# A change to a kernel

A Trainium2 kernel in raw Bass. Each change is traced through the code before it is run; then its result is given, and at the end why.

## The inputs

From the reference program:

~~~python
D_MODEL = 2048
BATCH = 1
SEQ = 256
DEPTH = 1
MIX_WIDTH = D_MODEL
GDN_WIDTH = MIX_WIDTH // 2
GDN_HEAD_DIM = 128
GDN_HEADS = GDN_WIDTH // GDN_HEAD_DIM
GDN_CHUNK = 64
CONV_WIDTH = 4
RG_WIDTH = MIX_WIDTH - GDN_WIDTH
RG_BLOCKS = 8
RG_BLOCK_DIM = RG_WIDTH // RG_BLOCKS
LRU_C = 8.0
N_GROUPS = 4
EXPERTS_PER_GROUP = 8
N_EXPERTS = N_GROUPS * EXPERTS_PER_GROUP
TOP_K = 2
EXPERT_FF = D_MODEL // 4
NORM_EPS = 1e-6
IN_COLS = 4 * GDN_WIDTH + 2 * GDN_HEADS + 2 * RG_WIDTH
kernel_name = "hymba_gdn_rglru_hmoe_block"
~~~

The reference program's inputs, by name, type and shape:

~~~text
x: float32 [1, 256, 2048]
norm_mix_w: float32 [1, 2048]
w_in: float32 [1, 2048, 6160]
gdn_conv_w: float32 [1, 4, 3072]
gdn_a_log: float32 [1, 8]
gdn_dt_bias: float32 [1, 8]
gdn_norm_w: float32 [1, 128]
rg_conv_w: float32 [1, 4, 1024]
rg_conv_b: float32 [1, 1024]
rg_w_rgate: float32 [1, 8, 128, 128]
rg_b_rgate: float32 [1, 1024]
rg_w_igate: float32 [1, 8, 128, 128]
rg_b_igate: float32 [1, 1024]
rg_lambda: float32 [1, 1024]
rg_norm_w: float32 [1, 1024]
w_out: float32 [1, 2048, 2048]
norm_ffn_w: float32 [1, 2048]
router_w_group: float32 [1, 2048, 4]
router_b_group: float32 [1, 4]
router_w_expert: float32 [1, 2048, 32]
router_b_expert: float32 [1, 32]
expert_w1: float32 [1, 32, 2048, 512]
expert_w3: float32 [1, 32, 2048, 512]
expert_w2: float32 [1, 32, 512, 2048]
norm_final_w: float32 [2048]
~~~

## The kernel

This version passes the check below. Parts that the changes do not touch are left out, as marked.

~~~python
from contextlib import ExitStack
import numpy as np
import concourse.bass as bass
from concourse import mybir
F32 = mybir.dt.float32
F32R = mybir.dt.float32r
I32 = mybir.dt.int32
BF16 = mybir.dt.bfloat16
U32 = mybir.dt.uint32
ALU = mybir.AluOpType
ACT = mybir.ActivationFunctionType
AX = mybir.AxisListType
P = 128
D = 2048
T = 256
NT = T // P
KD = D // P
NH = 8
HD = 128
TAPS = 4
GW = NH * HD
NG = 4
EG = 8
NE = NG * EG
FF = 512
FC = FF // P
SLOTS = 64
PIECE = 2048
RING = 3
COMB = (6, 7, 0, 1)
WOUT = [(n, c) for n in range(4) for c in (0, 2)] + [(n, c) for n in range(4) for c in (1, 3)]
LEVELS = 7
EPS = 1e-6
# ... lines 34 to 36 left out
HD2 = D // 2
# ... lines 38 to 42 left out
C_ID = 0
C_BIG = C_ID + P
C_LV = C_BIG + P
C_TRI = C_LV + LEVELS * P
C_ONE = C_TRI + P
C_IO = C_ONE + P
C_GRP = C_IO + SLOTS + 1
C_SEL = C_GRP + NE
C_END = C_SEL + 16
# ... lines 52 to 56 left out
Q_LAM = 19
Q_RGN = 20
Q_NG = 21
Q_OFF = 23
Q_BETA = 24
NQ = 26
def constants():
    c = np.zeros((P, C_END), np.float32)
    j, i = np.meshgrid(np.arange(P), np.arange(P), indexing="ij")
# ... lines 66 to 69 left out
        c[:, C_LV + l * P:C_LV + (l + 1) * P] = (j // (2 * b) == i // (2 * b)) & (j // b % 2 == 0) & (i // b % 2 == 1)
    c[:, C_TRI:C_TRI + P] = j < i
# ... lines 72 to 78 stand in the diff
        self.eng, self.sem, self.base, self.n = eng, sem, 0, 0
    def __call__(self, ins):
# ... lines 81 to 98 left out
def build(nc, ins, out, slots=SLOTS):
    (x, norm_mix_w, w_in, gdn_conv_w, gdn_a_log, gdn_dt_bias, gdn_norm_w, rg_conv_w, rg_conv_b, rg_w_rgate,
     rg_b_rgate, rg_w_igate, rg_b_igate, rg_lambda, rg_norm_w, w_out, norm_ffn_w, router_w_group,
     router_b_group, router_w_expert, router_b_expert, expert_w1, expert_w3, expert_w2, norm_final_w, const) = ins
    with ExitStack() as ctx:
        def sb(name, shape, dt=F32):
            return ctx.enter_context(nc.sbuf_tensor(name, shape, dt))
        def sem(name):
            return ctx.enter_context(nc.semaphore(name))
        bank = [ctx.enter_context(nc.psum_tensor(f"bank{i}", [P, 512], F32)) for i in range(8)]
        with ExitStack() as rounded:
            def sbr(name, shape):
                return rounded.enter_context(nc.sbuf_tensor(name, shape, F32R))
            parts = sbr("act_parts", [P, 2, KD, T])
            wparts = sbr("w_parts", [P, RING, 2, PIECE])
            sbr("ew5_r", [P, 4096])
            fw_r = sbr("fw_r", [P, 6 * 2048])
# ... lines 116 to 122 left out
        hT = sb("hT", [P, KD, T])
        mixT = sb("mixT", [P, KD, T])
        cst = sb("cst", [P, C_END])
# ... lines 126 to 130 left out
            def take(self, *dims):
                n = int(np.prod(dims))
                a = self.ap[:, self.at:self.at + n]
                self.at += n
                assert self.at <= self.size, (self.at, self.size)
                if len(dims) == 1:
                    return a
                names = "abcd"[:len(dims)]
                return a.rearrange(f"p ({' '.join(names)}) -> p {' '.join(names)}", **dict(zip(names, dims)))
        raw = fw[:, 0:RING * PIECE].rearrange("p (s n) -> p s n", s=RING)
# ... lines 141 to 170 left out
        prm = R6.take(NQ, NH)
# ... lines 172 to 174 left out
        mixw = sb("mixw", [P, KD])
        ffnw = sb("ffnw", [P, KD])
        sums = sb("sums", [P, NT, 4])
        k1 = sb("k1", [P, NT])
        wk = sb("wk", [P, NT])
        cqc = sb("cqc", [P, NT])
        rk = sb("rk", [P, NT])
        sdk = sb("sdk", [P, NT])
        oss = sb("oss", [P, NT])
        fr = sb("fr", [P, NT])
        fi = sb("fi", [P, NT])
# ... lines 186 to 204 stand in the diff
        px = fw_r[:, 6144:8192].rearrange("p (q k t) -> p q k t", q=2, k=4)
        wfin = fw[:, 0:D]
        ahead = [fw[:, 6144:8192], spare[:, :]]
        rw = cst[:, C_BIG:C_BIG + KD * 36].rearrange("p (k n) -> p k n", k=KD)
        rb = cst[:, C_BIG + KD * 36:C_BIG + KD * 36 + 36]
        R4 = Region(misc[:, D:], 640)
# ... lines 211 to 218 left out
        slot = R4.take(NT, NE + 2)
# ... lines 220 to 236 left out
        R5r = Region(parts[:, 0].rearrange("p a b -> p (a b)"), 4096)
        R5r.at = R5.at - NT * 2 * 3 * SLOTS
# ... lines 239 to 242 left out
        xT = hT[:, :, :]
        junk2 = fw[:, D:2 * D]
        junk3 = cst[:, C_BIG + KD * 36 + 36:C_BIG + KD * 36 + 548]
        ident = cst[:, C_ID:C_ID + P]
# ... lines 247 to 253 stand in the diff
        s_high = sem("s_high")
        s_restD = sem("s_restD")
        s_hH = sem("s_hH")
        s_hL = sem("s_hL")
# ... lines 258 to 264 left out
        s_init = sem("s_init")
        s_vecT = sem("s_vecT")
# ... lines 267 to 278 stand in the diff
        s_prm = sem("s_prm")
        s_proj = sem("s_proj")
# ... lines 281 to 283 left out
        s_evac = sem("s_evac")
        s_rx = sem("s_rx")
# ... lines 286 to 292 stand in the diff
        s_rgmm = sem("s_rgmm")
        s_ri = sem("s_ri")
# ... lines 295 to 317 left out
        s_r1m = sem("s_r1m")
        s_r1 = sem("s_r1")
# ... lines 320 to 326 stand in the diff
        s_yrt = sem("s_yrt")
        s_yr = sem("s_yr")
# ... lines 329 to 331 left out
        s_ph = sem("s_ph")
        s_k1 = sem("s_k1")
# ... lines 334 to 340 stand in the diff
        s_rw = sem("s_rw")
        s_hss = sem("s_hss")
# ... lines 343 to 352 left out
        s_x3 = sem("s_x3")
        s_h2l = sem("s_h2l")
# ... lines 355 to 361 stand in the diff
        s_gex = sem("s_gex")
        s_route = sem("s_route")
# ... lines 364 to 373 left out
        s_placeT = sem("s_placeT")
        s_comb = sem("s_comb")
# ... lines 376 to 382 stand in the diff
        s_g = sem("s_g")
        s_Y = sem("s_Y")
# ... lines 385 to 391 left out
        w_in_v = w_in[0].rearrange("(k p) n -> p k n", p=P)
        BLOCK_COL = [0, GW, 2 * GW, 3 * GW, 4 * GW + 2 * NH, 5 * GW + 2 * NH]
        x_v = x[0].rearrange("(t p) d -> p t d", p=P)
        w_out_v = w_out[0].rearrange("(k p) n -> p k n", p=P)
        out_v = out[0].rearrange("(t p) d -> p t d", p=P)
# ... lines 397 to 420 stand in the diff
                sp.dma_start(raw[:, b % RING].rearrange("p (k n) -> p k n", k=KD),
                             w_in_v[:, :, bass.ds(h * P + BLOCK_COL[b], P)]).then_inc(s_win[b % RING], 16)
            def load_rg(h):
                sp.dma_start(rgw[:, 0, :], rg_w_rgate[0, h]).then_inc(s_rgw, 16)
                sp.dma_start(rgw[:, 1, :], rg_w_igate[0, h]).then_inc(s_rgw, 16)
            for b in range(6):
# ... lines 427 to 437 stand in the diff
            with sp.Fori(1, NH) as h:
                for b in range(6):
# ... lines 440 to 446 left out
            for m, (n, c) in enumerate(WOUT):
                slot_free(NH * 6 + m)
                sp.dma_start(raw[:, m % RING].rearrange("p (k n) -> p k n", k=4),
                             w_out_v[:, c * 4:c * 4 + 4, n * 512:(n + 1) * 512]).then_inc(s_win[m % RING], 16)
                if m == RING - 1:
                    sp.wait_ge(s_prm, 1)
                    sp.dma_start(x2, x_v).then_inc(s_x2r, 16)
                    sp.dma_start(ffnp[:, :], norm_ffn_w[0].rearrange("(p k) -> p k", k=KD)).then_inc(s_ffnp, 16)
                if m == 10:
# ... lines 456 to 459 left out
                    sp.dma_start(rb[:, 0:NG], router_b_group.broadcast_to([P, NG])).then_inc(s_rw, 16)
                    sp.dma_start(rb[:, NG:], router_b_expert.broadcast_to([P, NE])).then_inc(s_rw, 16)
# ... lines 462 to 473 left out
            sp.dma_start(ahead[0], expert_piece(AHEAD, 0)[:, 0:D]).then_inc(s_ahead, 16)
            sp.wait_ge(s_mix, 2 * NH)
            sp.dma_start(ahead[1], expert_piece(AHEAD, 0)[:, D:D + 1024]).then_inc(s_ahead, 16)
# ... lines 477 to 511 left out
            sp.dma_start(wfin, norm_final_w.rearrange("(a d) -> a d", a=1).broadcast_to([P, D])).then_inc(s_wfin, 16)
# ... lines 513 to 518 left out
        def _(pe):
            def mm(o, l, r, start, stop):
# ... lines 521 to 546 stand in the diff
                for b in range(6):
                    o = bank[b % 2][:, 0:T]
                    wait_piece(h * 6 + b)
                    if b >= 2 or not isinstance(h, int):
# ... lines 551 to 556 stand in the diff
                        if k == KD - 1:
                            l.then_inc(s_proj, 1)
                        yield
            def keys(h):
                pe.wait_ge(s_silu, h * 3 + 2)
                mm(bank[5][:, :], cq[:, 1, 0:P], cq[:, 0:2, :].rearrange("p b i -> p (b i)"), True, True)
                mm(bank[4][:, 0:T], cq[:, 1, P:T], cq[:, 0:2, P:T], True, True).then_inc(s_kk, 1)
# ... lines 564 to 575 left out
            def gates(h):
# ... lines 577 to 580 left out
                mm(bank[6][:, T:], rgw[:, 1, :], xc, True, True).then_inc(s_rgmm, 1)
# ... lines 582 to 586 left out
            def square_sums(h):
                pe.wait_ge(s_sqy, h + 1)
                mm(bank[6][:, 0:T], ones, sqy, True, True).then_inc(s_ssy, 1)
            def heads(h, fill, last_done, nxt):
# ... lines 591 to 621 left out
                mm(bank[5][:, 0:P], tt[:, 1, 0, :], vt[:, 0, :], True, True).then_inc(s_y0m, 1)
                fill(4)
                pe.wait_ge(s_y0, h + 1)
                mm(bank[5][:, P:2 * P], A[:, 1, 1, :], yv[:, 0, :], True, True).then_inc(s_r1m, 1)
                pe.wait_ge(s_w, h + 1)
                mm(bank[7][:, 0:P], A[:, 0, 0, :], yv[:, 0, :], True, True)
                mm(bank[7][:, P:T], A[:, 0, 1, :], yv[:, 0, :], False, False)
                fill(4)
                pe.wait_ge(s_r1, h + 1)
                mm(bank[5][:, 2 * P:3 * P], tt[:, 1, 1, :], yv[:, 1, :], True, True).then_inc(s_y1m, 1)
                fill(4)
# ... lines 633 to 648 stand in the diff
                steps = project(i)
                def fill(n):
                    for _ in range(n):
                        next(steps, None)
                heads(i - 1, fill, not first, i)
                keys(i)
                for _ in steps:
# ... lines 656 to 684 left out
            steps = early()
# ... lines 686 to 790 left out
            def gate_slots():
                for pair in range(2):
                    at = pair * 4
# ... lines 794 to 921 left out
                    combine(pe.snap(r * NQUAD + (NQUAD - 1)), 1, t)
# ... lines 923 to 944 stand in the diff
                    act.wait_ge(s_proj, g - RING + 1)
# ... lines 946 to 961 stand in the diff
                if b == 3:
                    act.activation(thz, src, ACT.Tanh, scale=0.5)
                act.activation((th[:, 0], th[:, 1], th[:, 2], zr, xr, gg)[b], src, ACT.Copy).then_inc(s_evac, 1)
            def tanh_half(h, b):
                act.wait_ge(s_conv, h * 3 + b + 1)
                act.activation(th[:, b], cq[:, b], ACT.Tanh, scale=0.5).then_inc(s_th, 1)
            def squares(h):
                act.wait_ge(s_silu, h * 3 + 2)
                act.activation(sq, cq[:, 0, :], ACT.Square).then_inc(s_sq2, 1)
# ... lines 971 to 980 left out
            def roots(h):
# ... lines 982 to 986 left out
                act.activation(sqy, bank[6][:, 0:T], ACT.Sqrt, bias=eps_c[:, 0:1]).then_inc(s_yrt, 1)
# ... lines 988 to 998 left out
            def gates(h):
                act.wait_ge(s_rgmm, h + 1)
                act.wait_ge(s_ph, h + 1)
                act.activation(lru[:, 0], bank[6][:, 0:T], ACT.Tanh, scale=0.5, bias=ph_bias(0)).then_inc(s_ri, 1)
                act.activation(lru[:, 1], bank[6][:, T:], ACT.Tanh, scale=0.5, bias=ph_bias(1)).then_inc(s_ri, 1)
            def gelu_square(h):
                act.wait_ge(s_evac, h * 6 + 6)
                act.activation(gl2, gg, ACT.Square, scale=GELU_C ** 0.5).then_inc(s_gsq, 1)
            def factors(h):
# ... lines 1008 to 1010 left out
                act.activation(lru[:, 5], lru[:, 2], ACT.Tanh).then_inc(s_a, 1)
                act.wait_ge(s_gv, h + 1)
                act.activation(gl2, gl2, ACT.Tanh, scale=GELU_S).then_inc(s_gth, 1)
            def key_norms(h):
                act.wait_ge(s_k1, h + 1)
                act.activation(sdk[:, :], k1[:, :], ACT.Sqrt).then_inc(s_sdk, 1)
                act.wait_ge(s_m2, h + 1)
                act.activation(lru[:, 4], lru[:, 5], ACT.Sqrt, scale=-1.0).then_inc(s_mu, 1)
            def y_square(h):
                act.wait_ge(s_y, h + 1)
                act.activation(sqy, yb, ACT.Square, scale=0.5 * QSCALE).then_inc(s_sqy, 1)
            def heads(h, between):
                between(0)
                for lv in range(1, LEVELS):
                    act.wait_ge(s_P, h * (LEVELS - 1) + lv)
                    act.activation(pm, bank[3][:, T:].rearrange("p (t i) -> p t i", t=NT), ACT.Copy).then_inc(s_Pc, 1)
                    between(lv)
                act.wait_ge(s_y0m, h + 1)
                act.activation(yv[:, 0, :], bank[5][:, 0:P], ACT.Copy).then_inc(s_y0, 1)
                between(LEVELS)
                act.wait_ge(s_y1m, h + 1)
                act.activation(yv[:, 2, :], bank[5][:, 2 * P:3 * P], ACT.Copy).then_inc(s_y1, 1)
# ... lines 1033 to 1044 stand in the diff
            gelu_square(0)
            gates(0)
            PER = 2
            def body(i, first):
                h = i - 1
                def between(n):
                    if n == 0:
                        high(h * 6 + 8, 2, h * 2 + 3, (0,))
                    elif n == 1:
# ... lines 1054 to 1095 left out
            act.activation(px[:, 0], mixT[:, 0:4, :], ACT.Copy).then_inc(s_mixH, 1)
# ... lines 1097 to 1144 left out
            def row_squares(n, t):
                act.activation(junk3, x2[:, t, n * 512:(n + 1) * 512], ACT.Square,
                               accum_out=sums[:, t, n:n + 1]).then_inc(s_sums, 1)
# ... lines 1148 to 1175 left out
            for t in range(NT):
                act.activation(le[:, t, 0:NG], lg[:, t, 0:NG], ACT.Exp, bias=gts[:, t, 0:1],
                               accum_out=gts[:, t, 1:2])
# ... lines 1179 to 1183 left out
            def gate_slots(n):
                act.wait_ge(s_gsm, n + 1)
                for side in range(2):
                    rows = slice(side * 64, side * 64 + SLOTS)
# ... lines 1188 to 1191 left out
            def gathered(n, banks):
                for g in (1, 3, 5, 7):
                    act.wait_ge(s_xg, n * 8 + g + 1)
                    for c in range(2):
                        l = act.activation(xT[:, 2 * g + c, :], bank[banks[g]][:, c * T:(c + 1) * T], ACT.Copy,
                                           scale=ffnp[:, 2 * g + c:2 * g + c + 1])
                    l.then_inc(s_xeA, 1)
            def quad(n, last):
                for j in range(QUAD):
# ... lines 1201 to 1204 left out
                    act.activation(hs, bank[2][:, :], ACT.Copy, scale=gs[:, j:j + 1]).then_inc(s_hs, 1)
                    act.wait_ge(s_HT, e + 1)
                    act.activation(eth, bank[3][:, :].rearrange("p (k i) -> p k i", k=FC)[:, :, 0:SLOTS],
                                   ACT.Tanh, scale=0.5).then_inc(s_eth, 1)
# ... lines 1209 to 1218 left out
                    for i in range(2):
# ... lines 1220 to 1223 left out
                        for side in range(2):
                            act.activation(y_hi[side * 64:side * 64 + 64, side ^ (j % 2), i * 512:(i + 1) * 512],
                                           bank[4 + i][side * 64:side * 64 + 64, :], ACT.Copy).then_inc(s_yeA, 1)
# ... lines 1227 to 1233 left out
            for t in range(NT):
                act.wait_ge(s_add[t], rounds * (4 * NP))
                link(act.activation(junk2, x2[:, t], ACT.Square, accum_out=stat[:, t:t + 1]))
                act.activation(stat[:, 2 + t:3 + t], stat[:, t:t + 1], ACT.Sqrt, scale=1.0 / D,
                               bias=eps_c[:, 0:1]).then_inc(s_frt, 1)
        @block.vector
        def _(dve):
            link = Link(dve, l_dve)
            V = nc.vector
            def log1p(out_, u, tmp, x2_, r_):
                link(V.tensor_scalar(tmp, u, 2.0, None, ALU.add))
                link(V.reciprocal(r_, tmp))
                link(V.tensor_tensor(tmp, u, r_, ALU.mult))
                link(V.tensor_tensor(x2_, tmp, tmp, ALU.mult))
                link(V.tensor_scalar(r_, x2_, 2.0 / 15, None, ALU.mult))
                for c in (13, 11, 9, 7, 5, 3):
# ... lines 1250 to 1309 stand in the diff
                    if s == 0:
                        if q == "rx":
                            i = V.tensor_scalar(o, src, pc[:, Q_RGC + j:Q_RGC + j + 1], pc[:, Q_CB:Q_CB + 1],
                                                ALU.mult, ALU.add)
# ... lines 1314 to 1316 left out
                    else:
                        w = pc[:, Q_RGC + j:Q_RGC + j + 1] if q == "rx" else pc[:, j * 3 + q:j * 3 + q + 1]
                        i = V.scalar_tensor_tensor(o[:, s:], src[:, 0:T - s], w, o[:, s:], ALU.mult, ALU.add)
# ... lines 1320 to 1327 left out
            def conv(h, b):
                dve.wait_ge(s_evac, h * 6 + b + 1)
                conv_taps(h, cq[:, b], th[:, b], b, s_conv)
            def silu(h, b):
                dve.wait_ge(s_th, h * 3 + b + 1)
                V.scalar_tensor_tensor(cq[:, b], th[:, b], 1.0, cq[:, b], ALU.add, ALU.mult).then_inc(s_silu, 1)
# ... lines 1334 to 1338 left out
            def head_params(h):
                V.tensor_copy(ph[:, :], prm[:, :, h]).then_inc(s_ph, 1)
                dve.wait_ge(s_ph, h + 1)
            def gates(h):
                dve.wait_ge(s_gsq, h + 1)
                V.scalar_tensor_tensor(gl2, gl2, 1.0, gg, ALU.add, ALU.mult).then_inc(s_gv, 1)
                dve.wait_ge(s_ri, h * 2 + 2)
                V.tensor_scalar(lru[:, 2], lru[:, 0], 1.0, ph[:, Q_LAM:Q_LAM + 1], ALU.add, ALU.mult).then_inc(s_la, 1)
            def factors(h):
# ... lines 1348 to 1350 left out
                V.scalar_tensor_tensor(lru[:, 5], lru[:, 4], 1.0, lru[:, 5], ALU.add, ALU.mult).then_inc(s_m2, 1)
# ... lines 1352 to 1363 left out
            def finish(h, rgn):
# ... lines 1365 to 1368 left out
                V.reciprocal(sqy, sqy).then_inc(s_yr, 1)
# ... lines 1370 to 1372 left out
            def system(h):
# ... lines 1374 to 1378 left out
                V.scalar_tensor_tensor(A[:, :, 2, :], bank[4][:, 0:T].rearrange("p (b i) -> p b i", b=2), wk[:, 1:2],
                                       Dk[:, 2:3, :].broadcast_to([P, 2, P]), ALU.mult, ALU.mult).then_inc(s_aa, 1)
# ... lines 1381 to 1384 left out
                V.tensor_tensor(tt[:, 1], idb_, atm[:, 0], ALU.subtract).then_inc(s_X, 1)
# ... lines 1386 to 1391 left out
            def query_norms(h):
                dve.wait_ge(s_ssm, h + 1)
                V.tensor_scalar(cqc[:, :], bank[4][:, T + NT:T + 2 * NT], 4.0 * HD * EPS, 16.0 * HD * EPS * EPS,
                                ALU.mult, ALU.add).then_inc(s_w, 1)
                dve.wait_ge(s_w, h + 1)
            def heads(h, between):
                LU = LEVELS - 1
                between(0)
                for lv in range(1, LEVELS):
                    dve.wait_ge(s_U, h * LU + lv)
                    u = bank[2][:, :].rearrange("p (b t i) -> p b t i", b=2, t=NT)
                    if lv < LU - 1:
                        V.tensor_tensor(tt[:, 0], tt[:, 0], u[:, 0], ALU.subtract).then_inc(s_T, 1)
# ... lines 1405 to 1407 left out
                    elif lv == LU - 1:
                        V.tensor_tensor(tt, tt, u, ALU.subtract).then_inc(s_T, 1)
                    else:
                        dve.wait_ge(s_T, h * LU + LU)
                        V.tensor_tensor(tt[:, 1], tt[:, 1], u[:, 1], ALU.subtract).then_inc(s_X, 1)
# ... lines 1413 to 1415 left out
                V.tensor_tensor(yv[:, 1, :], vt[:, 1, :], bank[5][:, P:2 * P], ALU.subtract).then_inc(s_r1, 1)
                between(LEVELS)
            def recur(h):
                link(V.scalar_tensor_tensor(lru[:, 1], lru[:, 1], 1.0, xc, ALU.add, ALU.mult))
                dve.wait_ge(s_mu, h + 1)
                link(V.scalar_tensor_tensor(lru[:, 2], lru[:, 1], 0.5, lru[:, 4], ALU.mult, ALU.mult))
# ... lines 1422 to 1445 stand in the diff
            norm_sums(0)
            head_params(0)
            system(0)
            def body(i, first):
                h = i - 1
                def between(n):
                    if n == 0:
                        gates(h)
                    elif n == 1:
# ... lines 1455 to 1493 left out
            V.tensor_tensor(px[:, 1], mixT[:, 0:4, :], px[:, 0], ALU.subtract).then_inc(s_mixL, 1)
# ... lines 1495 to 1584 left out
            at = {}
# ... lines 1586 to 1723 left out
            def quad(n, q, first, last):
                b3 = bank[3][:, :].rearrange("p (k i) -> p k i", k=FC)
                for j in range(QUAD):
# ... lines 1727 to 1747 left out
                    for i in range(2):
                        for side in range(2):
                            half = side ^ (j % 2)
                            rows, cols = slice(side * 64, side * 64 + 64), slice(i * 512, (i + 1) * 512)
# ... lines 1752 to 1775 left out
        def _(pool):
# ... lines 1777 to 1822 left out
~~~

## The check

Each version is built for the chip and then run in the instruction-level simulator with its race detector on. The run must end, and the outputs must be finite and agree with the reference within bounds. A version can fail by a data race, a semaphore race, a deadlock, NaN or inf, wrong values, a read of memory that it has not written, or a refusal by the build. The simulator fills memory that was never written with NaN and refuses most reads of bytes that still belong to an earlier tile.

## Change 1, to the kernel above

~~~diff
--- before.py
+++ after.py
@@ -72,7 +72,7 @@
     c[:, C_ONE:C_ONE + P] = 1
     c[:, C_IO:C_IO + SLOTS + 1] = np.arange(SLOTS + 1)
     c[:, C_GRP:C_GRP + NE] = np.arange(NE) // EG
-    c[:16, C_SEL:C_SEL + 16] = np.eye(16)
+    c[:32, C_SEL:C_SEL + 16] = np.concatenate([np.eye(16)] * 2)
     return c
 class Link:
     def __init__(self, eng, sem):
@@ -186,19 +186,29 @@
         rgp = sb("rgp", [P, 1])
         eps_c = sb("eps_c", [P, 2])
         stat = sb("stat", [P, 8])
-        rows = sb("rows", [16, 3, P])
+        rows = sb("rows", [NH, 3, P])
         gb = R1b.take(3, P)
-        rows_d = nc.dram_tensor("decay_rows", (16, 3 * P), F32, kind="Internal").ap()
+        rows_d = nc.dram_tensor("decay_rows", (NH, 3 * P), F32, kind="Internal").ap()
         xn = mixT[:, :, :].rearrange("p (t k) i -> p t (k i)", t=NT)
         R0 = Region(fw[:, RING * PIECE:], 6144)
         junk = R0.take(D)
         wba = R0.take(KD, 16)
         vec = R0.take(2, P)
-        bar = R0.take(12, T)
-        tkn = R0.take(4, NT, 16)
-        lamt = R0.take(6, NH)
-        par16 = R0.take(4)
-        cmask = R0.take(T)
+        wbp_at = RING * PIECE + R0.at
+        R0.take(KD * 32)
+        wbp = fw_r[:, wbp_at:wbp_at + KD * 32].rearrange("p (k q n) -> p k q n", k=KD, q=2)
+        dg = R0.take(NT, P)
+        st = R0.take(12)
+        bas = R0.take(T)
+        zz, uu, eu, lp, lt1, lt2, sp3 = (R0.take(NT + 1, NH) for _ in range(7))
+        gk = R0.take(NT, NH)
+        bt = R0.take(NT, NH)
+        alog = R0.take(NH)
+        ealog = R0.take(NH)
+        dtb = R0.take(NH)
+        junkd = hT[:, 0:4, :].rearrange("p a b -> p (a b)")
+        below = cst[:, C_TRI:C_TRI + P]
+        sel = cst[0:32, C_SEL:C_SEL + 16]
         x2 = fw[:, 8192:12288].rearrange("p (t d) -> p t d", t=NT)
         hn_hi = [fw_r[:, D:2 * D], fw_r[:, 2 * D:3 * D]]
         hn_lo = [misc_r[:, 0:D], fw_r[:, 0:D]]
@@ -247,7 +257,15 @@
         ones = cst[:, C_ONE:C_ONE + P]
         FIRST = (0, 1, 4, 5, 6, 0, 1, 4)
         s_cst = sem("s_cst")
-        s_x = sem("s_x")
+        s_x = [sem(f"s_xin{i}") for i in range(2)]
+        s_id = sem("s_id")
+        s_xsum = sem("s_xsum")
+        s_wbH = sem("s_wbH")
+        s_wbL = sem("s_wbL")
+        s_bas = sem("s_bas")
+        s_tok = sem("s_tok")
+        s_bu = sem("s_bu")
+        s_gk = sem("s_gk")
         s_vec = sem("s_vec")
         s_wba = sem("s_wba")
         s_win = [sem(f"s_win{b}") for b in range(RING)]
@@ -267,12 +285,9 @@
         s_xss = sem("s_xss")
         s_xh = sem("s_xh")
         s_xT = sem("s_xT")
-        s_hT = sem("s_hT")
-        s_hTa = sem("s_hTa")
         s_ba = sem("s_ba")
         s_bath = sem("s_bath")
         s_barow = sem("s_barow")
-        s_lex = sem("s_lex")
         s_par = sem("s_par")
         s_alog = sem("s_alog")
         s_tokT = sem("s_tokT")
@@ -286,7 +301,6 @@
         s_gsq = sem("s_gsq")
         s_gv = sem("s_gv")
         s_gth = sem("s_gth")
-        s_gate = sem("s_gate")
         s_rows = sem("s_rows")
         s_gbm = sem("s_gbm")
         s_gb = sem("s_gb")
@@ -320,7 +334,6 @@
         s_y1m = sem("s_y1m")
         s_y1 = sem("s_y1")
         s_o = sem("s_o")
-        s_oss = sem("s_oss")
         s_sqy = sem("s_sqy")
         s_ssy = sem("s_ssy")
         s_rt = sem("s_rt")
@@ -334,7 +347,6 @@
         s_mix = sem("s_mix")
         l_dve = sem("l_dve")
         l_act = sem("l_act")
-        l_pool = sem("l_pool")
         s_x2r = sem("s_x2r")
         s_x2 = sem("s_x2")
         s_ffnp = sem("s_ffnp")
@@ -355,7 +367,6 @@
         s_turn = sem("s_turn")
         s_cnt = sem("s_cnt")
         s_tri = sem("s_tri")
-        s_mask = sem("s_mask")
         s_h2T = sem("s_h2T")
         s_h2mm = sem("s_h2mm")
         s_lgt = sem("s_lgt")
@@ -376,7 +387,6 @@
         s_add = [sem("s_add0"), sem("s_add1")]
         s_xeA = sem("s_xeA")
         s_xeD = sem("s_xeD")
-        s_H = sem("s_H")
         s_hs = sem("s_hs")
         s_HT = sem("s_HT")
         s_eth = sem("s_eth")
@@ -397,24 +407,9 @@
         CAP = slots
         @block.sync
         def _(sp):
-            sp.dma_start(xn, x_v).then_inc(s_x, 16)
-            sp.dma_start(cst[:, :], const).then_inc(s_cst, 16)
-            rv = [(vec[0:96, 0, :], gdn_conv_w[0].rearrange("j (b h p) -> (j b h) p", p=P, h=NH)),
-                  (vec[0:32, 1, :], rg_conv_w[0].rearrange("j (h p) -> (j h) p", p=P)),
-                  (vec[32:40, 1, :], rg_conv_b[0].rearrange("(h p) -> h p", p=P)),
-                  (vec[40:48, 1, :], rg_b_rgate[0].rearrange("(h p) -> h p", p=P)),
-                  (vec[48:56, 1, :], rg_b_igate[0].rearrange("(h p) -> h p", p=P)),
-                  (vec[56:64, 1, :], rg_lambda[0].rearrange("(h p) -> h p", p=P)),
-                  (vec[64:72, 1, :], rg_norm_w[0].rearrange("(h p) -> h p", p=P)),
-                  (vec[72:88, 1, :], norm_mix_w[0].rearrange("(h p) -> h p", p=P)),
-                  (vec[88:89, 1, :], gdn_norm_w),
-                  (vec[89:105, 1, :], norm_ffn_w[0].rearrange("(h p) -> h p", p=P))]
-            for to, of in rv:
-                sp.dma_start(to, of).then_inc(s_vec, 16)
-            sp.dma_start(wba, w_in_v[:, :, 4 * GW:4 * GW + 2 * NH]).then_inc(s_wba, 16)
-            sp.wait_ge(s_init, 1)
-            sp.dma_start(par16[8:16, 0:1], gdn_a_log.rearrange("a h -> h a")).then_inc(s_alog, 16)
-            sp.dma_start(par16[8:16, 1:2], gdn_dt_bias.rearrange("a h -> h a")).then_inc(s_alog, 16)
+            for t in range(NT):
+                sp.dma_start(xn[:, t], x_v[:, t]).then_inc(s_x[t], 16)
+            sp.dma_start(cst[:, 0:P], const[:, 0:P]).then_inc(s_id, 16)
             def slot_free(g):
                 sp.wait_ge(s_restD, g - RING + 1)
             def load_block(h, b):
@@ -427,11 +422,14 @@
                 if b >= RING:
                     slot_free(b)
                 load_block(0, b)
+                if b == 0:
+                    sp.dma_start(wba, w_in_v[:, :, 4 * GW:4 * GW + 2 * NH]).then_inc(s_wba, 16)
+                    sp.dma_start(cst[:, P:], const[:, P:]).then_inc(s_cst, 16)
             load_rg(0)
             def load_decay(h):
                 sp.dma_start(gb.rearrange("p a b -> p (a b)"),
-                             rows_d[bass.ds(h + NH, 1), :].broadcast_to([P, 3 * P])).then_inc(s_gb, 16)
-            sp.wait_ge(s_barow, 2)
+                             rows_d[bass.ds(h, 1), :].broadcast_to([P, 3 * P])).then_inc(s_gb, 16)
+            sp.wait_ge(s_barow, 1)
             sp.dma_start(rows_d, rows.rearrange("p a b -> p (a b)")).then_inc(s_rows, 16)
             sp.wait_ge(s_rows, 16)
             load_decay(0)
@@ -521,26 +519,47 @@
                 return nc.tensor.matmul(o, l, r, start=start, stop=stop, skip_group_check=True)
             def tr(o, i, n=P):
                 return nc.tensor.transpose(o, i, ident[0:n, 0:n])
-            pe.wait_ge(s_cst, 16)
+            pe.wait_ge(s_id, 16)
             pe.wait_ge(s_vec, 16 * 10)
             tr(bank[7][:, 0:96], vec[0:96, 0, :], 96)
             tr(bank[7][:, 96:201], vec[0:105, 1, :], 105).then_inc(s_vecT, 1)
-            for k2 in range(KD // 2):
-                if k2 == 0:
-                    pe.wait_ge(s_xh, NT)
-                if k2 >= 4:
-                    pe.wait_ge(s_hT if k2 % 2 == 0 else s_hTa, (k2 - 4) // 2 + 1)
+            def scaled_T(k2, t):
                 for k in range(2):
-                    for t in range(NT):
-                        l = tr(bank[k2 % 4][:, (k * NT + t) * P:(k * NT + t + 1) * P],
-                               xn[:, t, (2 * k2 + k) * P:(2 * k2 + k + 1) * P])
-                l.then_inc(s_xT, 1)
-            pe.wait_ge(s_hT, 4)
-            pe.wait_ge(s_hTa, 4)
-            pe.wait_ge(s_wba, 16)
-            for k in range(KD):
-                l = mm(bank[4][0:16, 0:T], wba[:, k, :], hT[:, k, :], k == 0, k == KD - 1)
-            l.then_inc(s_ba, 1)
+                    l = mm(bank[k2 if k2 < 7 else 1][:, (k * NT + t) * P:(k * NT + t + 1) * P],
+                           xn[:, t, (2 * k2 + k) * P:(2 * k2 + k + 1) * P], dg[:, t, :], True, True)
+                return l
+            for t in range(NT):
+                pe.wait_ge(s_xh, t + 1)
+                for k2 in range(7):
+                    l = scaled_T(k2, t)
+                    if t == NT - 1:
+                        l.then_inc(s_xT, 1)
+            pe.wait_ge(s_hL, 2)
+            for t in range(NT):
+                l = scaled_T(7, t)
+            l.then_inc(s_xT, 1)
+            def beta_decay(ks):
+                for k in ks:
+                    mm(bank[2][0:32, 0:T], wbp[:, k].rearrange("p q n -> p (q n)"), parts[:, 0, k, :], k == 0, k == KD - 1)
+                    l = mm(bank[2][0:16, 0:T], wbp[:, k, 0, :], parts[:, 1, k, :], False, k == KD - 1)
+                return l
+            def token_major():
+                pe.wait_ge(s_cst, 16)
+                pe.wait_ge(s_bas, 1)
+                for t in range(NT):
+                    l = mm(bank[6][:, 32 + t * 16:48 + t * 16], bas[0:32, t * P:(t + 1) * P], sel, True, True)
+                l.then_inc(s_tok, 1)
+            def running_sums():
+                pe.wait_ge(s_gk, 1)
+                g = gk.rearrange("p t h -> p (t h)")
+                mm(bank[6][:, 0:16], below, g, True, False)
+                mm(bank[6][:, 0:16], ident, g, False, True)
+                mm(bank[6][:, 16:24], ones, gk[:, 0, :], True, True)
+                for t in range(NT):
+                    o = bank[6][0:NH, T + t * P:T + (t + 1) * P]
+                    mm(o, gk[:, t, :], below, True, False)
+                    l = mm(o, gk[:, t, :], ident, False, True)
+                l.then_inc(s_tokT, 1)
             def wait_piece(g):
                 pe.wait_ge(s_restD, g + 1)
             def project(h):
@@ -551,6 +570,8 @@
                         pe.wait_ge(s_evac, h * 6 + b - 1)
                     w = wparts[:, b % RING].rearrange("p a (k n) -> p a k n", k=KD)
                     for k in range(KD):
+                        if isinstance(h, int) and h == 0 and b == 0 and k % 2 == 0:
+                            pe.wait_ge(s_hL, k // 2 + 1)
                         mm(o, w[:, 0, k, :], parts[:, 0, k, :], k == 0, False)
                         mm(o, w[:, 0, k, :], parts[:, 1, k, :], False, False)
                         l = mm(o, w[:, 1, k, :], parts[:, 0, k, :], False, k == KD - 1)
@@ -633,16 +654,20 @@
                 pe.wait_ge(s_y1, h + 1)
                 mm(bank[7][:, P:T], A[:, 0, 2, :], yv[:, 2, :], False, True).then_inc(s_o, 1)
                 fill(8)
+            pe.wait_ge(s_wbL, 1)
             pe.wait_ge(s_hL, 4)
-            for _ in project(0):
+            beta_decay(range(0, 8))
+            steps = project(0)
+            for n in range(6 * KD):
+                next(steps)
+                if n == KD - 1:
+                    beta_decay(range(8, KD)).then_inc(s_ba, 1)
+                elif n == KD + 7:
+                    token_major()
+                elif n == 3 * KD - 1:
+                    running_sums()
+            for _ in steps:
                 pass
-            pe.wait_ge(s_barow, 2)
-            for q, of in enumerate((8, 9, 7)):
-                for t in range(NT):
-                    l = tr(bank[7][:, (q * NT + t) * 16:(q * NT + t + 1) * 16],
-                           bar[0:16, of, t * P:(t + 1) * P], 16)
-            l.then_inc(s_tokT, 1)
-            pe.wait_ge(s_barow, 1)
             keys(0)
             gates(0)
             def body(i, first):
@@ -923,22 +948,29 @@
         @block.scalar
         def _(act):
             link = Link(act, l_act)
-            act.wait_ge(s_x, 16)
+            rv = [(vec[0:96, 0, :], gdn_conv_w[0].rearrange("j (b h p) -> (j b h) p", p=P, h=NH)),
+                  (vec[0:32, 1, :], rg_conv_w[0].rearrange("j (h p) -> (j h) p", p=P)),
+                  (vec[32:40, 1, :], rg_conv_b[0].rearrange("(h p) -> h p", p=P)),
+                  (vec[40:48, 1, :], rg_b_rgate[0].rearrange("(h p) -> h p", p=P)),
+                  (vec[48:56, 1, :], rg_b_igate[0].rearrange("(h p) -> h p", p=P)),
+                  (vec[56:64, 1, :], rg_lambda[0].rearrange("(h p) -> h p", p=P)),
+                  (vec[64:72, 1, :], rg_norm_w[0].rearrange("(h p) -> h p", p=P)),
+                  (vec[72:88, 1, :], norm_mix_w[0].rearrange("(h p) -> h p", p=P)),
+                  (vec[88:89, 1, :], gdn_norm_w),
+                  (vec[89:105, 1, :], norm_ffn_w[0].rearrange("(h p) -> h p", p=P))]
+            for to, of in rv:
+                act.dma_start(to, of).then_inc(s_vec, 16)
             act.wait_ge(s_init, 1)
-            for t in range(NT):
-                link(act.activation(junk, xn[:, t], ACT.Square, accum_out=stat[:, t:t + 1]))
-            act.activation(stat[:, 2:4], stat[:, 0:2], ACT.Sqrt, scale=1.0 / D, bias=eps_c[:, 0:1]).then_inc(s_xss, 1)
-            act.wait_ge(s_par, 1)
-            for k2 in range(1, KD // 2, 2):
-                act.wait_ge(s_xT, k2 + 1)
-                for k in range(2):
-                    l = act.activation(hT[:, 2 * k2 + k, :], bank[k2 % 4][:, k * T:(k + 1) * T], ACT.Copy,
-                                       scale=mixw[:, 2 * k2 + k:2 * k2 + k + 1])
-                l.then_inc(s_hTa, 1)
-            for c in range(4):
-                act.wait_ge(s_hT, c + 1)
-                act.wait_ge(s_hTa, c + 1)
-                act.activation(parts[:, 0, c * 4:c * 4 + 4, :], hT[:, c * 4:c * 4 + 4, :], ACT.Copy).then_inc(s_hH, 1)
+            act.activation(st[:, 8:9], eps_c[:, 0:1], ACT.Sqrt)
+            act.wait_ge(s_x[0], 16)
+            link(act.activation(junk, xn[:, 0], ACT.Square, accum_out=st[:, 0:1]))
+            act.activation(st[:, 4:5], st[:, 0:1], ACT.Sqrt, scale=1.0 / D, bias=eps_c[:, 0:1]).then_inc(s_xss, 1)
+            act.wait_ge(s_x[1], 16)
+            link(act.activation(junk[:, 0:HD2], xn[:, 1, 0:HD2], ACT.Square, accum_out=st[:, 1:2]))
+            act.wait_ge(s_xsum, 1)
+            act.activation(st[:, 5:6], st[:, 1:2], ACT.Sqrt, scale=1.0 / D, bias=st[:, 2:3]).then_inc(s_xss, 1)
+            act.dma_start(alog, gdn_a_log.broadcast_to([P, NH])).then_inc(s_alog, 16)
+            act.dma_start(dtb, gdn_dt_bias.broadcast_to([P, NH])).then_inc(s_alog, 16)
             def high(g, slot, use, halves=(0, 1)):
                 act.wait_ge(s_win[slot], use * 16)
                 if not (isinstance(g, int) and g < RING):
@@ -946,16 +978,32 @@
                 for i in halves:
                     cols = slice(i * PIECE // 2, (i + 1) * PIECE // 2)
                     act.activation(wparts[:, slot, 0, cols], raw[:, slot, cols], ACT.Copy).then_inc(s_high, 1)
-            for g in range(RING):
-                high(g, g, 1)
+            act.wait_ge(s_par, 1)
+            for k2 in range(KD // 2):
+                act.wait_ge(s_xT, k2 + 1)
+                for k in range(2):
+                    l = act.activation(parts[:, 0, 2 * k2 + k, :], bank[k2 if k2 < 7 else 1][:, k * T:(k + 1) * T], ACT.Copy,
+                                       scale=mixw[:, 2 * k2 + k:2 * k2 + k + 1])
+                l.then_inc(s_hH, 1)
+                if k2 == 3:
+                    act.wait_ge(s_wba, 16)
+                    act.activation(wbp[:, :, 0, :], wba, ACT.Copy).then_inc(s_wbH, 1)
+                    high(0, 0, 1)
+            high(1, 1, 1)
+            high(2, 2, 1)
             act.wait_ge(s_alog, 32)
-            act.activation(par16[0:16, 2:3], par16[0:16, 0:1], ACT.Exp).then_inc(s_lex, 1)
-            act.wait_ge(s_par, 2)
-            act.activation(lamt[:, 1], lamt[:, 0], ACT.Exp, scale=-1.0).then_inc(s_lex, 1)
-            act.wait_ge(s_ba, 1)
-            act.activation(bar[0:16, 0], bank[4][0:16, 0:T], ACT.Tanh, scale=0.5).then_inc(s_bath, 1)
-            act.wait_ge(s_barow, 1)
-            act.activation(bar[0:16, 3], bar[0:16, 2], ACT.Exp, scale=-1.0).then_inc(s_bath, 1)
+            act.activation(ealog, alog, ACT.Exp)
+            def beta_decay():
+                act.wait_ge(s_ba, 1)
+                act.activation(bas[0:32, :], bank[2][0:32, 0:T], ACT.Copy).then_inc(s_bas, 1)
+            def beta_decay_exp():
+                act.wait_ge(s_bu, 1)
+                act.activation(bt, bank[6][:, 32:64].rearrange("p (t n) -> p t n", t=NT)[:, :, 0:NH], ACT.Tanh, scale=0.5)
+                act.activation(eu, uu, ACT.Exp, scale=-1.0).then_inc(s_bath, 1)
+            def decay_rows():
+                act.wait_ge(s_tokT, 1)
+                act.activation(rows[:, 0:NT], bank[6][0:NH, T:].rearrange("p (t i) -> p t i", t=NT), ACT.Copy)
+                act.activation(rows[:, NT], bank[6][0:NH, T + P:], ACT.Copy).then_inc(s_barow, 1)
             def evac(h, b):
                 act.wait_ge(s_proj, h * 6 + b + 1)
                 src = bank[b % 2][:, 0:T]
@@ -1033,12 +1081,23 @@
                 between(LEVELS + 1)
             def ph_bias(i):
                 return ph[:, Q_BR + i:Q_BR + i + 1]
-            for b in range(6):
-                evac(0, b)
-                if b < 5:
-                    high(b + RING, b % RING, b // RING + 2)
-                if 1 <= b <= 3:
-                    tanh_half(0, b - 1)
+            evac(0, 0)
+            beta_decay()
+            high(3, 0, 2)
+            beta_decay_exp()
+            tanh_half(0, 0)
+            evac(0, 1)
+            high(4, 1, 2)
+            tanh_half(0, 1)
+            evac(0, 2)
+            decay_rows()
+            high(5, 2, 2)
+            tanh_half(0, 2)
+            evac(0, 3)
+            high(6, 0, 3)
+            evac(0, 4)
+            high(7, 1, 3)
+            evac(0, 5)
             squares(0)
             act.wait_ge(s_prm, 2)
             decays(0)
@@ -1250,60 +1309,64 @@
                     link(V.scalar_tensor_tensor(r_, r_, 2.0 / c, x2_, ALU.add, ALU.mult))
                 link(V.scalar_tensor_tensor(out_, r_, 2.0, tmp, ALU.add, ALU.mult))
             V.memset(eps_c[:, 0:1], EPS)
-            V.memset(eps_c[:, 1:2], 4 * EPS)
-            link(V.memset(par16, 0.0))
-            link(V.memset(cmask, 1.0))
-            V.memset(cmask.rearrange("p (c i) -> p c i", c=NT)[:, :, 0:1], 0.0).then_inc(s_init, 1)
+            V.memset(eps_c[:, 1:2], 4 * EPS).then_inc(s_init, 1)
+            dve.wait_ge(s_xss, 1)
+            link(V.reciprocal(st[:, 6:7], st[:, 4:5]))
+            dve.wait_ge(s_id, 16)
+            V.tensor_scalar(dg[:, 0], ident, st[:, 6:7], None, ALU.mult).then_inc(s_xh, 1)
+            dve.wait_ge(s_x[1], 16)
+            xh = xn[:, 1, HD2:]
+            V.tensor_tensor_reduce(junkd, xh, xh, 1.0 / D, EPS, ALU.mult, ALU.add, st[:, 2:3]).then_inc(s_xsum, 1)
+            dve.wait_ge(s_xss, 2)
+            link(V.reciprocal(st[:, 7:8], st[:, 5:6]))
+            V.tensor_scalar(dg[:, 1], ident, st[:, 7:8], None, ALU.mult).then_inc(s_xh, 1)
             dve.wait_ge(s_vecT, 1)
             V.tensor_copy(mixw[:, :], bank[7][:, 168:184]).then_inc(s_par, 1)
-            link(V.tensor_copy(lamt[:, 1], bank[7][:, 152:160]))
-            V.scalar_tensor_tensor(lamt[:, 0], lamt[:, 1], -1.0, lamt[:, 1], ALU.mult, ALU.max).then_inc(s_par, 1)
-            V.tensor_scalar(lamt[:, 2], bank[7][:, 152:160], -1.0, 0.0, ALU.mult, ALU.max)
+            dve.wait_ge(s_par, 1)
+            def rest(g, slot):
+                dve.wait_ge(s_high, g * 2 + 2)
+                V.tensor_tensor(wparts[:, slot, 1, :], raw[:, slot, :], wparts[:, slot, 0, :],
+                                ALU.subtract).then_inc(s_restD, 1)
+            for k2 in range(KD // 2):
+                dve.wait_ge(s_hH, k2 + 1)
+                for k in range(2):
+                    l = V.scalar_tensor_tensor(parts[:, 1, 2 * k2 + k, :], bank[k2 if k2 < 7 else 1][:, k * T:(k + 1) * T],
+                                               mixw[:, 2 * k2 + k:2 * k2 + k + 1], parts[:, 0, 2 * k2 + k, :],
+                                               ALU.mult, ALU.subtract)
+                l.then_inc(s_hL, 1)
+                if k2 == 3:
+                    dve.wait_ge(s_wbH, 1)
+                    V.tensor_tensor(wbp[:, :, 1, :], wba, wbp[:, :, 0, :], ALU.subtract).then_inc(s_wbL, 1)
+                    rest(0, 0)
+            rest(1, 1)
+            V.tensor_scalar(zz[:, NT, :], bank[7][:, 152:160], -1.0, None, ALU.mult)
             V.tensor_copy(prm[:, 0:Q_BR, :], bank[7][:, 0:Q_BR * NH].rearrange("p (q h) -> p q h", h=NH))
             V.tensor_scalar(prm[:, Q_BR:Q_LAM, :], bank[7][:, Q_BR * NH:Q_LAM * NH].rearrange("p (q h) -> p q h", h=NH),
                             0.5, None, ALU.mult)
             V.tensor_scalar(prm[:, Q_RGN, :], bank[7][:, 160:168], 0.5, None, ALU.mult)
             V.tensor_scalar(gnw[:, :], bank[7][:, 184:185], 0.5, None, ALU.mult)
-            V.tensor_copy(ffnw[:, :], bank[7][:, 185:201])
-            dve.wait_ge(s_xss, 1)
-            link(V.reciprocal(stat[:, 4:6], stat[:, 2:4]))
-            for t in range(NT):
-                V.tensor_scalar(xn[:, t], xn[:, t], stat[:, 4 + t:5 + t], None, ALU.mult).then_inc(s_xh, 1)
-            for k2 in range(0, KD // 2, 2):
-                dve.wait_ge(s_xT, k2 + 1)
-                for k in range(2):
-                    l = V.tensor_scalar(hT[:, 2 * k2 + k, :], bank[k2 % 4][:, k * T:(k + 1) * T],
-                                        mixw[:, 2 * k2 + k:2 * k2 + k + 1], None, ALU.mult)
-                l.then_inc(s_hT, 1)
-            for c in range(4):
-                dve.wait_ge(s_hH, c + 1)
-                V.tensor_tensor(parts[:, 1, c * 4:c * 4 + 4, :], hT[:, c * 4:c * 4 + 4, :],
-                                parts[:, 0, c * 4:c * 4 + 4, :], ALU.subtract).then_inc(s_hL, 1)
-            def rest(g, slot):
-                dve.wait_ge(s_high, g * 2 + 2)
-                V.tensor_tensor(wparts[:, slot, 1, :], raw[:, slot, :], wparts[:, slot, 0, :],
-                                ALU.subtract).then_inc(s_restD, 1)
-            for g in range(RING):
-                rest(g, g)
-            B = [bar[0:16, i] for i in range(12)]
-            dve.wait_ge(s_bath, 1)
-            dve.wait_ge(s_alog, 32)
-            link(V.tensor_scalar(B[9], B[0], 0.5, 0.5, ALU.mult, ALU.add))
-            link(V.tensor_scalar(B[1], bank[4][0:16, 0:T], par16[0:16, 1:2], None, ALU.add))
-            V.scalar_tensor_tensor(B[2], B[1], -1.0, B[1], ALU.mult, ALU.max).then_inc(s_barow, 1)
-            V.tensor_scalar(B[4], B[1], 0.0, None, ALU.max)
-            link(V.tensor_scalar(par16[0:16, 3:4], par16[0:16, 2:3], -1.0, None, ALU.mult))
-            dve.wait_ge(s_bath, 2)
-            log1p(B[6], B[3], B[5], B[7], B[0])
-            rest(3, 0)
-            link(V.tensor_tensor(B[5], B[4], B[6], ALU.add))
-            link(V.tensor_scalar(B[6], B[5], par16[0:16, 3:4], None, ALU.mult))
-            link(V.tensor_tensor_scan(B[8], cmask[0:16, :], B[6], 0.0, ALU.mult, ALU.add))
-            b8 = B[8].rearrange("p (c i) -> p c i", c=NT)
-            V.tensor_copy(rows[:, 0:NT], b8)
-            link(V.tensor_copy(rows[:, NT], B[8][:, P:T]))
-            V.tensor_tensor(B[7].rearrange("p (c i) -> p c i", c=NT), b8[:, :, P - 1:P].broadcast_to([16, NT, P]),
-                            b8, ALU.subtract).then_inc(s_barow, 1)
+            link(V.tensor_copy(ffnw[:, :], bank[7][:, 185:201]))
+            rest(2, 2)
+            def all_tokens(a):
+                return a.rearrange("p (a h) -> p a h", a=1).broadcast_to([P, NT, NH])
+            def decay_inputs():
+                dve.wait_ge(s_tok, 1)
+                dve.wait_ge(s_alog, 32)
+                link(V.tensor_tensor(zz[:, 0:NT], bank[6][:, 32:64].rearrange("p (t n) -> p t n", t=NT)[:, :, NH:],
+                                     all_tokens(dtb), ALU.add))
+                V.scalar_tensor_tensor(uu, zz, -1.0, zz, ALU.mult, ALU.max).then_inc(s_bu, 1)
+            def decay_steps():
+                dve.wait_ge(s_bath, 1)
+                log1p(lp, eu, lt1, lt2, sp3)
+                link(V.scalar_tensor_tensor(sp3, zz, 0.0, lp, ALU.max, ALU.add))
+                V.scalar_tensor_tensor(gk, sp3[:, 0:NT], -1.0, all_tokens(ealog), ALU.mult, ALU.mult).then_inc(s_gk, 1)
+                V.tensor_scalar(prm[:, Q_LAM, :], sp3[:, NT, :], -0.5 * 8.0, None, ALU.mult)
+                V.tensor_scalar(prm[:, Q_BETA:Q_BETA + NT, :], bt, 0.5, 0.5, ALU.mult, ALU.add)
+            def decay_columns():
+                dve.wait_ge(s_barow, 1)
+                link(V.tensor_scalar(prm[:, Q_NG:Q_NG + NT, :], bank[6][:, 0:16].rearrange("p (t h) -> p t h", t=NT),
+                                     -1.0, None, ALU.mult))
+                V.tensor_tensor(prm[:, Q_OFF, :], prm[:, Q_NG, :], bank[6][:, 16:24], ALU.add).then_inc(s_prm, 1)
             def conv_taps(h, o, src, q, step):
                 for j in range(TAPS - 1, -1, -1):
                     s = TAPS - 1 - j
@@ -1422,24 +1485,22 @@
                 link(V.tensor_tensor_scan(lru[:, 0], lru[:, 3], lru[:, 2], 0.0, ALU.mult, ALU.add))
                 V.tensor_tensor(yb, lru[:, 0], gg, ALU.mult).then_inc(s_y, 1)
             params(0)
-            for b in range(3):
-                conv(0, b)
-                if b:
-                    rest(b + 3, b)
-                silu(0, b)
-            dve.wait_ge(s_lex, 2)
-            log1p(lamt[:, 3], lamt[:, 1], lamt[:, 4], lamt[:, 5], lamt[:, 0])
-            link(V.tensor_tensor(lamt[:, 4], lamt[:, 2], lamt[:, 3], ALU.add))
-            V.tensor_scalar(prm[:, Q_LAM, :], lamt[:, 4], -0.5 * 8.0, None, ALU.mult)
+            conv(0, 0)
+            decay_inputs()
+            rest(3, 0)
+            decay_steps()
+            silu(0, 0)
+            conv(0, 1)
+            rest(4, 1)
+            silu(0, 1)
+            decay_columns()
+            conv(0, 2)
+            rest(5, 2)
+            silu(0, 2)
             rest(6, 0)
             conv_rx(0)
             rest(7, 1)
             silu_z(0)
-            dve.wait_ge(s_tokT, 1)
-            link(V.tensor_copy(tkn, bank[7][:, 0:P].rearrange("p (q t i) -> p q t i", q=4, t=NT)))
-            V.tensor_scalar(prm[:, Q_NG:Q_NG + NT, :], tkn[:, 0, :, NH:], -1.0, None, ALU.mult)
-            V.tensor_copy(prm[:, Q_OFF, :], tkn[:, 2, 0, NH:])
-            V.tensor_copy(prm[:, Q_BETA:Q_BETA + NT, :], tkn[:, 1, :, 0:NH]).then_inc(s_prm, 1)
             dve.wait_ge(s_prm, 1)
             V.tensor_copy(pc[:, Q_NG:], prm[:, Q_NG:, 0]).then_inc(s_prm, 1)
             dve.wait_ge(s_prm, 2)
~~~

### Trace

1. Hunks in order.
   - `C_SEL` becomes two stacked 16x16 identities on rows 0-31.
   - `rows`/`rows_d` shrink to `NH` rows. `R0` drops `bar, tkn, lamt, par16, cmask` and gains `wbp` (F32R view), `dg, st, bas, zz..sp3, gk, bt, alog, ealog, dtb`. `junkd` sits on `hT`.
   - Semaphores: `s_x` becomes a pair. New are `s_id, s_xsum, s_wbH, s_wbL, s_bas, s_tok, s_bu, s_gk`. Eight are removed.
   - Sync: x is loaded per half, the identity first, the rest of `cst` after block 0; `s_barow` is waited at 1.
   - PE: transposes become matmuls by `diag(1/rms)`. Beta/decay goes to bank 2, token-major values and running sums to bank 6.
   - ACT: it issues the `vec` loads, splits the norm, writes `parts[:,0]` from PSUM, and starts head 0 in a new order.
   - DVE: `tensor_tensor_reduce`, `parts[:,1]` from PSUM, decay per token, new order for head 0.

2. Space in `R0`: 2048 + 256 + 256 + 512 + 256 + 12 + 256 + 7·24 + 16 + 16 + 3·8 = 3820, under 6144. `wbp_at` = 6144 + 2560 = 8704, and 8704 + 512 lies inside `fw_r` (12288). The reserved `R0.take(KD * 32)` covers exactly these bytes.

3. `x2` covers `fw[:, 8192:]`, that is, `R0` from `wba` on. Does its DMA, released by `sp.wait_ge(s_prm, 1)`, meet a live reader? `s_prm` now rises in `decay_columns`. Before it on DVE come all reads of `zz, sp3, bt, eu`. `gk` is read by PE before `s_tokT`, which ACT waits before `s_barow`, which DVE waits. `bas` is read before `s_tok`. `vec, dg, wbp` are read earlier on PE. All of these precede the increment.

4. Norm. Token half 0: `st[:,4]` = sqrt(sum/D + EPS), inc `s_xss` to 1. Half 1: ACT sums the first 1024 columns into `st[:,1]`; DVE gives sum·(1/D) + EPS in `st[:,2]`, inc `s_xsum`; ACT takes sqrt(st1/D + st2). The value is right. `link` separates each accumulator from its reader, and each `reciprocal` from `tensor_scalar`. `junkd` is 4·256 = 1024 elements, equal to `HD2`; `xh` matches. The operands of `tensor_tensor_reduce` are all SBUF fp32; its argument order cannot be checked from the lines, but scale, initial value, two ops and accumulator read naturally.

5. `scaled_T`: lhsT is `xn` [tokens, dims], rhs `dg` [tokens, tokens]; the output is scaled x transposed. Columns (k·2+t)·128 fit the reader `k*T:(k+1)*T`. Each matmul has start and stop, so a cleared bank bit harms nothing: the Trainium skill's PSUM page says `first_mm` clears bits, not data.
   - k2 = 0..6 use banks 0..6; `s_xT` reaches k2+1 only in the t=1 pass, so nobody reads a bank still to be written.
   - k2 = 7 reuses bank 1 after `s_hL >= 2`, which follows DVE's read of bank 1 and, through `s_hH`, ACT's.
   - Bank 7 holds the vectors and is untouched.

6. Does project(0) overwrite an unread bank? b=0 writes bank 0 after `s_hL >= 4`. b=1 writes bank 1, holding k2=7; at b=0, k=14 PE waited `s_hL >= 8`. Safe. For k=8, `s_hL >= 5` covers `parts` 8 and 9.

7. `beta_decay` in bank 2: k=0 opens the 32-row group, the 16-row matmul adds onto it; k=8..15 follow at n=15, after `s_hL >= 8`. Banks 0 and 1 alone are used in between, so no other start clears bank 2's bits. Rows 0-15 hold w_hi·(x_hi+x_lo), rows 16-31 w_lo·x_hi; `sel` sums the two. `wbp` is written in F32R, and PE waits `s_wbL`.

8. Bank 6: k2=6 is drained by `s_hL >= 8`. `token_major` writes columns 32-63 and waits for `s_cst` and `s_bas`. DVE reads `NH:` columns, then `s_bu`; ACT reads the beta columns, then `s_bath`; DVE, then `s_gk`; PE only then writes columns 0-24 and 256-511. Strictly ordered, no collision. Each accumulating pair in `running_sums` is start then add with no other start between.

9. Values. `below` + `ident` gives an inclusive sum per 128 tokens, as the scan reset by `cmask` did. `Q_OFF` = -cumsum + total of chunk 0, the old `B[7]`. `zz[:,NT]` = -lambda gives softplus(-lambda), times -4. `gk` = -softplus·exp(alog). `rows` receives t=0, t=1 and t=1 again, as before; `rows_d[ds(h,1)]` matches the missing offset.

10. Same-engine and uncounted writes. `ealog` has no increment, but a later ACT instruction increments `s_bath`; ScalarE is strict FIFO on the skill's engine page, and DVE waits it. `zz[:,NT]` and the `prm` copies precede `link(V.tensor_copy(ffnw...))`. `mixw` is self-waited by `s_par`. `Q_NG` is linked before `Q_OFF`.

11. Can the order lock?
   - k2=3: ACT raises `s_hH` 4, then `s_wbH`, then `high(0)`; DVE takes these in that order and raises `s_restD` to 1. ACT k2=7 needs `s_xT` 8, which needs only `s_hL` 2.
   - ACT evac(0,0) needs `s_proj` 1 (n=15). PE stops at n=23 for `s_bas`, which follows evac(0,0) and `s_ba`. DVE's `rest(3,0)` needs `s_high` 8 from `high(3,0,2)`, placed before `beta_decay_exp`; its load needs `s_restD` 1.
   - PE's b=2 needs `s_evac` 1 and `s_restD` 3, both earlier. After n=47 it waits `s_gk`; DVE raises it after `s_bath`, which ACT raises without `s_proj` 3.
   - DVE `decay_columns` needs `s_barow`: ACT evac(0,2), then `s_tokT`. `silu(0,1)` earlier needs tanh_half(0,1), behind only `s_proj` 2 and `high(4)`.
   - `high(6)` needs block 6, loaded after Sync passes `s_barow` 1 and `s_rows`; `decay_rows` stands before it.

12. Bank 6 is next written by PE `gates(0)`, whose waits are partly left out. It reads `xc`, made by `conv_rx(0)`, which follows `decay_columns` on DVE; that follows ACT through `s_barow`. Bank 4 for `keys(0)` was drained by `s_hL >= 8`, so the removed `s_barow` wait is not needed there.

13. Pool's use of `cst` and of removed names is left out and supports no finding. `s_vec`, on ACT's queue, is waited only at its full 160 and `s_alog` at its full 32.

14. No printed line yields a fault. The riskiest new access is bank 6, shared by PE, ACT and DVE; the `s_tok`/`s_bu`/`s_bath`/`s_gk`/`s_tokT`/`s_barow` chain closes it. Remaining doubt lies in left-out lines and the new reduce instruction. A pass is expected.

Verdict before the run: it passes the check (chance of passing: 80 in 100).

### Result

The version passed the check. It also gave the right result on a Trainium2 chip.

## Why change 1 passed

A near version failed with a data race:

~~~text
PsumBankConflict: PSUM bank conflict (core 0): DVE READ(bank6) and the earlier Activation READ(bank6) both use PSUM bank 6, partitions 0-31, and nothing orders them: the earlier instruction is Activation instruction #46 and engine DVE is only synchronized with Activation instructions through #43.
Prior Instruction I-4718 : ACT Activation wait:S[s_tok]>=1 out=[dt.float32@fw_set+9924:[[12288, 128], [1, 16]]] in=[dt.float32@bank6_set+32:[[512, 128], [16, 2], [1, 8]], 0, 0.5, 0] func=ActivationFunctionType.Tanh 
[cut]
~~~

From that version to this one:

~~~diff
--- before.py
+++ after.py
@@ -998,7 +998,6 @@
                 act.activation(bas[0:32, :], bank[2][0:32, 0:T], ACT.Copy).then_inc(s_bas, 1)
             def beta_decay_exp():
-                act.wait_ge(s_tok, 1)
+                act.wait_ge(s_bu, 1)
                 act.activation(bt, bank[6][:, 32:64].rearrange("p (t n) -> p t n", t=NT)[:, :, 0:NH], ACT.Tanh, scale=0.5)
-                act.wait_ge(s_bu, 1)
                 act.activation(eu, uu, ACT.Exp, scale=-1.0).then_inc(s_bath, 1)
             def decay_rows():
@@ -1365,5 +1364,5 @@
                 V.tensor_scalar(prm[:, Q_BETA:Q_BETA + NT, :], bt, 0.5, 0.5, ALU.mult, ALU.add)
             def decay_columns():
-                dve.wait_ge(s_tokT, 1)
+                dve.wait_ge(s_barow, 1)
                 link(V.tensor_scalar(prm[:, Q_NG:Q_NG + NT, :], bank[6][:, 0:16].rearrange("p (t h) -> p t h", t=NT),
                                      -1.0, None, ALU.mult))
~~~

The version holds at bank 6, which PE writes and both ACT and DVE read. The rule is on the Trainium skill's PSUM page and in the message: two engines may not touch one bank and quadrant together, two reads included.

After `s_tok`, DVE reads the decay columns in `decay_inputs` and ACT reads the beta columns for `bt`. Here ACT first passes `act.wait_ge(s_bu, 1)`. `s_bu` is raised by the `uu` instruction, which follows DVE's linked bank 6 read, so the two reads cannot overlap.

In the near version the Tanh waited only on `s_tok`, and `s_bu` was waited after it. The message shows exactly that Tanh, `wait:S[s_tok]>=1`, at `bank6_set+32`. The DVE partner is cut off. It is likely the `zz[:, 0:NT]` add, because by `decay_columns` DVE has passed `s_bath`, raised after the Tanh, and would be synchronised beyond #46.

The second hunk applies the same rule: with `s_tokT`, DVE's read in `decay_columns` and ACT's reads in `decay_rows` would both start from one increment. `s_barow` comes after ACT's reads. That pair on its own was not run.

The trace in hindsight. Step 8 decided it, with step 14 adding `s_barow`: its chain orders ACT's `bt` read after DVE's.

Small false statements:
- Step 4, "`link` separates each accumulator": `st[:, 2:3]` is covered by `s_xsum`.
- Step 7, "Banks 0 and 1 alone are used in between": n = 0 to 15 is b = 0, so bank 0 only.
- Step 8, "columns 0-24": the writes are 0:16 and 16:24, so 0 to 23.
- Step 11, "behind only `s_proj` 2 and `high(4)`": `tanh_half(0, 1)` also waits `s_conv` 2, and ACT has earlier waits on `s_ba` and `s_bu`. None makes a cycle.

Steps 12 and 13 leaned partly on left-out lines. Step 4 guessed the argument order of `tensor_tensor_reduce`. The passing runs settle those doubts for this version.

To carry over. When a change puts columns for two engines into one PSUM bank, check that their reads are ordered against each other, not merely each after the write: a wait on the producer's semaphore alone leaves two reads free to collide.
